# A change to a kernel

A Trainium2 kernel in Tile. Each change is traced through the code before it is run; then its result is given, and at the end why.

## The inputs

From the reference program:

~~~python
D_MODEL = 1024
BATCH = 1
SEQ = 512
DEPTH = 2
MIX_HALF = D_MODEL // 2
GMLP_GROUPS = 4
GMLP_DIM = MIX_HALF // GMLP_GROUPS
GMLP_CHUNK = 128
HGRN_HEADS = 4
HGRN_DK = 128
HGRN_DV = MIX_HALF // HGRN_HEADS
HGRN_CHUNK = 32
A_WIDTH = GMLP_GROUPS * GMLP_DIM
B_KWIDTH = HGRN_HEADS * HGRN_DK
B_VWIDTH = HGRN_HEADS * HGRN_DV
MIX_SPLITS = (A_WIDTH, A_WIDTH, B_KWIDTH, B_KWIDTH, B_VWIDTH, B_VWIDTH)
MIX_IN = 2 * A_WIDTH + 2 * B_KWIDTH + 2 * B_VWIDTH
MIX_OUT = A_WIDTH + B_VWIDTH
RWKV_HEAD = 64
RWKV_HEADS = D_MODEL // RWKV_HEAD
RWKV_DECAY_LORA = 64
RWKV_AAA_LORA = 64
RWKV_GATE_LORA = 128
D_FF = ((8 * D_MODEL // 3 + 127) // 128) * 128
N_EXPERTS = 8
TOP_K = 2
D_FF_EXPERT = D_FF // 2
N_EVEN = (DEPTH + 1) // 2
N_ODD = DEPTH // 2
RMS_EPS = 1e-6
LN_EPS = 1e-5
GN_EPS = 64e-5
F32 = jnp.float32
kernel_name = 'hybrid_gmlp_hgrn2_rwkv7_moe'
_first_inputs = setup_inputs
_narrow_inputs = setup_inputs
~~~

The reference program's inputs, by name, type and shape:

~~~text
x: float32 [1, 512, 1024]
norm_mix_g: float32 [2, 1024]
norm_ffn_g: float32 [2, 1024]
norm_out_g: float32 [1024]
mix_w_in: float32 [1, 1024, 3072]
mix_w_out: float32 [1, 1024, 1024]
gmlp_norm_g: float32 [1, 4, 128]
gmlp_w_s: float32 [1, 4, 128, 128]
gmlp_b_s: float32 [1, 4, 128]
hgrn_lb_logits: float32 [2, 512]
hgrn_onorm_g: float32 [1, 128]
ffn_w_gate: float32 [1, 1024, 2816]
ffn_w_up: float32 [1, 1024, 2816]
ffn_w_down: float32 [1, 2816, 1024]
rwkv_mix: float32 [1, 6, 1024]
rwkv_w_r: float32 [1, 1024, 1024]
rwkv_w_k: float32 [1, 1024, 1024]
rwkv_w_v: float32 [1, 1024, 1024]
rwkv_w_o: float32 [1, 1024, 1024]
rwkv_w0: float32 [1, 1024]
rwkv_w1: float32 [1, 1024, 64]
rwkv_w2: float32 [1, 64, 1024]
rwkv_a0: float32 [1, 1024]
rwkv_a1: float32 [1, 1024, 64]
rwkv_a2: float32 [1, 64, 1024]
rwkv_g1: float32 [1, 1024, 128]
rwkv_g2: float32 [1, 128, 1024]
rwkv_k_k: float32 [1, 1024]
rwkv_k_a: float32 [1, 1024]
rwkv_r_k: float32 [1, 16, 64]
rwkv_ln_g: float32 [1, 1024]
rwkv_ln_b: float32 [1, 1024]
moe_router: float32 [1, 1024, 8]
moe_router_b: float32 [1, 8]
moe_w_gate: float32 [1, 8, 1024, 1408]
moe_w_up: float32 [1, 8, 1024, 1408]
moe_w_down: float32 [1, 8, 1408, 1024]
~~~

## The kernel

This version passes the check below. Parts that the changes do not touch are left out, as marked.

~~~python
from contextlib import ExitStack
import numpy as np
import concourse.bass as bass
import concourse.tile as tile
from concourse import mybir
F32 = mybir.dt.float32
F32R = mybir.dt.float32r
F16 = mybir.dt.float16
BF16 = mybir.dt.bfloat16
U32 = mybir.dt.uint32
I32 = mybir.dt.int32
AF = mybir.ActivationFunctionType
OP = mybir.AluOpType
PS = bass.MemoryType.PSUM
T = 512
D = 1024
KD = D // 128
NTT = T // 128
C = 64
NCH = T // C
NE = 8
FF = 11
CAP = 148
# ... lines 24 to 82 left out
class Trunk:
    def __init__(self, ctx, tc, I):
        self.ctx, self.tc, self.nc, self.I = ctx, tc, tc.nc, I
        nc = self.nc
        self.consts = ctx.enter_context(tc.tile_pool(name="consts", bufs=1))
        self.wp = ctx.enter_context(tc.tile_pool(name="weights", bufs=3))
        self.psp = ctx.enter_context(tc.tile_pool(name="psum", bufs=8, space=PS))
        self.tmp = ctx.enter_context(tc.tile_pool(name="tmp", bufs=5))
        self.small = ctx.enter_context(tc.tile_pool(name="small", bufs=2))
# ... lines 92 to 102 left out
        self.ident = c.tile([128, 128], F32, name="ident")
        nc.gpsimd.affine_select(self.ident, self.ones, pattern=[[-1, 128]], base=0, channel_multiplier=1,
                                compare_op=OP.is_equal, fill=0.0)
# ... lines 106 to 112 left out
    def ps(self):
        return self.psp.tile([128, 512], F32, name="ps")
    def t(self):
        return self.tmp.tile([128, T], F32, name="tmp", bufs=5)
    def weight(self, src):
        kt, m = src.shape[1], src.shape[2]
        raw = self.wp.tile([128, 1024], F32, name="wraw", bufs=3)[:, :kt * m]
        self.nc.sync.dma_start(raw, src.rearrange("p k c -> p (k c)"))
        return self.split_w(raw, kt)
    def split_w(self, raw, kt):
        nc = self.nc
        n = raw.shape[1]
        hi = self.wp.tile([128, 1024], F32R, name="whi", bufs=2)[:, :n]
        lo = self.wp.tile([128, 1024], F32R, name="wlo", bufs=2)[:, :n]
# ... lines 127 to 129 left out
    def split(self, pool, src, name, bufs):
        nc = self.nc
        hi = pool.tile([128, T], F32R, name=name + "_hi", bufs=bufs)
        lo = pool.tile([128, T], F32R, name=name + "_lo", bufs=bufs)
# ... lines 134 to 136 left out
    def mm_w(self, ps, w, x, k0, ktot):
        nc = self.nc
        hi, lo = w
# ... lines 140 to 145 left out
    def mm_x(self, pss, src, x):
        nc = self.nc
        nb, nk = src.shape[0], src.shape[2]
        for b in range(nb):
            hi, lo = self.weight(src[b])
# ... lines 151 to 167 left out
        ps = self.ps()
# ... lines 169 to 176 left out
        nc.scalar.activation(s, ms, AF.Sqrt, bias=eps[:, 0:1])
# ... lines 178 to 185 left out
        ps = self.ps()
        nc.tensor.matmul(ps, self.ones, d, start=True, stop=True)
# ... lines 188 to 198 left out
    def even_mixer(self):
        nc, tc, I = self.nc, self.tc, self.I
        with ExitStack() as ctx:
# ... lines 202 to 224 left out
            bs = p.tile([128, 4, 128], F32, name="bs")
# ... lines 226 to 236 left out
            for hh in range(4):
# ... lines 238 to 250 left out
                bc3 = bc.rearrange("p (c s) -> p c s", c=NCH)
                nc.vector.tensor_sub(bc3, b3, b3[:, :, C // 2 - 1:C // 2].to_broadcast([128, NCH, C]))
                ro = p.tile([128, NCH], F32, name="rho", bufs=4)
                nc.vector.tensor_add(ro[:, :NCH - 1], bc3[:, :NCH - 1, C - 1], b3[:, 1:, C // 2 - 1])
                nc.scalar.activation(ro[:, :NCH - 1], ro[:, :NCH - 1], AF.Exp)
                en = self.t()
                nc.scalar.activation(en, bc, AF.Exp, scale=-1.0)
                ep = p.tile([128, NCH, C], F32, name="ep", bufs=4)
                nc.scalar.activation(ep, bc3, AF.Exp)
                nc.vector.tensor_mul(kk, kk, en.rearrange("p (c s) -> p c s", c=NCH))
                k2 = p.tile([128, NCH - 1, C], F32, name="ks", bufs=4)
                nc.vector.tensor_mul(k2, kk[:, :NCH - 1], ro[:, :NCH - 1, None].to_broadcast([128, NCH - 1, C]))
                qd.append(ep)
                kd.append(kk)
                ks.append(k2)
                rho.append(ro)
            for hh in range(4):
                pq = self.ps()
                self.mm_w(pq, self.weight(I["w_q"][hh]), xg, 0, KD)
# ... lines 270 to 272 left out
                nc.vector.tensor_mul(qd[hh], qd[hh], q.rearrange("p (c s) -> p c s", c=NCH))
            pi = [self.ps() for _ in range(NTT)]
            self.mm_x(pi, I["w_i"], xg)
            vi = []
            for i in range(NTT):
                t = p.tile([128, 512], F32, name="tm", bufs=9)
                nc.scalar.activation(t, pi[i], AF.Copy, scale=r[:, i:i + 1])
                vi.append(t)
            sm = []
            for hp in range(2):
                ss = p.tile([128, 2, NTT, C], F32, name="sm", bufs=2)
                nc.gpsimd.memset(ss, 0.0)
                pss = self.ps().rearrange("p (a i s) -> p a i s", a=2, i=NTT)
                for a in range(2):
                    for c in range(NCH):
                        q0 = (c % 2) * 64
                        nc.tensor.matmul(pss[q0:q0 + 64, a, c // 2], kd[2 * hp + a][:, c], qd[2 * hp + a][:, c],
                                         start=True, stop=True)
                nc.vector.copy_predicated(ss, keep[:, None, None, :].to_broadcast([128, 2, NTT, C]).bitcast(U32), pss)
                sm += [ss[:, 0], ss[:, 1]]
            kst = []
            for hh in range(4):
                pt = self.ps().rearrange("p (i s) -> p i s", i=NTT)
                for i in range(NTT):
                    n = 2 if i < NTT - 1 else 1
                    nc.tensor.transpose(pt[:n * 64, i], ks[hh][:, 2 * i:2 * i + n].rearrange("p c s -> p (c s)"), self.ident)
                kt = p.tile([128, NTT, 128], F32, name="kst", bufs=4)
                nc.scalar.activation(kt[:, :NTT - 1], pt[:, :NTT - 1], AF.Copy)
                nc.scalar.activation(kt[:64, NTT - 1], pt[:64, NTT - 1], AF.Copy)
                kst.append(kt)
            po = [self.ps() for _ in range(NTT)]
            R = [None] * 4
            for c in range(NCH):
                i, q0 = c // 2, (c % 2) * 64
                if c < NCH - 1:
                    pinc = self.ps()
                for hh in range(4):
                    hs = slice(hh * 128, (hh + 1) * 128)
                    vc = vi[i][q0:q0 + 64, hs]
                    oc = po[i][q0:q0 + 64, hs]
                    if c:
                        nc.tensor.matmul(oc, qd[hh][:, c], R[hh], start=True, stop=False)
                    nc.tensor.matmul(oc, sm[hh][q0:q0 + 64, i], vc, start=not c, stop=True)
                    if c < NCH - 1:
                        nc.tensor.matmul(pinc[:, hs], kst[hh][q0:q0 + 64, i], vc, start=True, stop=True)
                        rn = p.tile([128, 128], F32, name="R", bufs=8)
                        if c:
                            nc.vector.scalar_tensor_tensor(rn, R[hh], rho[hh][:, c:c + 1], pinc[:, hs],
                                                           op0=OP.mult, op1=OP.add)
                        else:
                            nc.vector.tensor_copy(rn, pinc[:, hs])
# ... lines 324 to 327 left out
            for i in range(NTT):
# ... lines 329 to 333 left out
                oz.append(o)
# ... lines 335 to 337 left out
            for i in range(NTT):
                for hh in range(4):
                    hs = slice(hh * 128, (hh + 1) * 128)
                    nc.vector.tensor_scalar(oz[i][:, hs], oz[i][:, hs], ro[:, i * 4 + hh:i * 4 + hh + 1], None, op0=OP.mult)
            pv = [self.ps() for _ in range(NTT)]
# ... lines 343 to 345 left out
            for i in range(NTT):
                t = p.tile([128, 512], F32, name="tm", bufs=9)
                nc.scalar.activation(t, pv[i], AF.Gelu_apprx_tanh, scale=r[:, i:i + 1])
                for g in range(4):
                    st = p.tile([128, 6], F32, name="bn", bufs=4)
                    nc.vector.bn_stats(st, t[:, g * 128:(g + 1) * 128])
                    nc.vector.bn_aggr(mv[:, i * 4 + g], st)
                vn.append(t)
            rv = self.rsqrt(mv[:, :, 1], self.eps5, "lnv")
            for i in range(NTT):
                for g in range(4):
                    gs = slice(g * 128, (g + 1) * 128)
# ... lines 358 to 360 left out
            for g in range(4):
                pu = self.ps()
                self.mm_w(pu, self.weight(I["w_u"][g]), xg, 0, KD)
                u = self.t()
                nc.vector.tensor_mul(u, pu, rB)
                nc.scalar.activation(u, u, AF.Gelu_apprx_tanh)
                pm = self.ps()
                for i in range(NTT):
                    nc.tensor.matmul(pm[:, i * 128:(i + 1) * 128], vn[i][:, g * 128:(g + 1) * 128], wst[:, g],
                                     start=True, stop=True)
                m = self.t()
                nc.vector.scalar_tensor_tensor(m.rearrange("p (i s) -> p i s", i=NTT),
                                               pm.rearrange("p (i s) -> p i s", i=NTT), self.v("gnorm", g),
                                               bs[:, g:g + 1, :].to_broadcast([128, NTT, 128]), op0=OP.mult, op1=OP.add)
                nc.vector.tensor_mul(m, m, u)
                y.append(self.split(p, m, "y", KD))
            for hh in range(4):
                pz = self.ps()
                self.mm_w(pz, self.weight(I["w_z"][hh]), xg, 0, KD)
# ... lines 380 to 382 left out
                pt = self.ps()
                for i in range(NTT):
                    nc.tensor.transpose(pt[:, i * 128:(i + 1) * 128], oz[i][:, hh * 128:(hh + 1) * 128], self.ident)
                m = self.t()
                nc.vector.scalar_tensor_tensor(m, pt, self.v("onorm"), z, op0=OP.mult, op1=OP.mult)
                y.append(self.split(p, m, "y", KD))
            for n in range(KD):
                ps = self.ps()
                self.mm_w(ps, self.weight(I["w_mo"][n]), y, 0, KD)
                nc.vector.tensor_add(self.h[n], self.h[n], ps)
    def dense_ffn(self):
        nc, tc, I = self.nc, self.tc, self.I
        with ExitStack() as ctx:
            p = ctx.enter_context(tc.tile_pool(name="ffn", bufs=1))
# ... lines 397 to 400 left out
            for n in range(22):
                pg, pu = self.ps(), self.ps()
                self.mm_w(pg, self.weight(I["ffn_g"][n]), xg, 0, KD)
                self.mm_w(pu, self.weight(I["ffn_u"][n]), xg, 0, KD)
                s = self.t()
                nc.vector.tensor_mul(s, pg, rB)
                nc.scalar.activation(s, s, AF.Silu)
                u = self.t()
                nc.vector.tensor_mul(u, pu, rB)
                nc.vector.tensor_mul(u, u, s)
                y.append(self.split(p, u, "y", 22))
            for n in range(KD):
                ps = self.ps()
                for k0, k1 in ((0, 8), (8, 16), (16, 22)):
                    self.mm_w(ps, self.weight(I["ffn_d"][n, :, k0:k1]), y, k0, 22)
                nc.vector.tensor_add(self.h[n], self.h[n], ps)
    def rwkv(self, hpool):
        nc, tc, I = self.nc, self.tc, self.I
# ... lines 419 to 425 stand in the diff
        s_kb, s_xm, s_xn = ExitStack(), ExitStack(), ExitStack()
        kbp = pool(s_kb, "kb", Rt)
        xmp = pool(s_xm, "xm", Rt)
        xnp = pool(s_xn, "xn", Rt)
        def xm():
            return xmp.tile([128, T + 1], F32R, name="xm", bufs=20)
        hg = []
        for k in range(KD):
            t = self.t()
            nc.vector.tensor_scalar(t, self.h[k], self.v("g_mix1", k), None, op0=OP.mult)
            hi, lo = xm(), xm()
            nc.gpsimd.memset(hi[:, 0:1].bitcast(F32), 0.0)
            nc.gpsimd.memset(lo[:, 0:1].bitcast(F32), 0.0)
            nc.scalar.activation(hi[:, 1:], t, AF.Copy)
            nc.vector.tensor_sub(lo[:, 1:], t, hi[:, 1:].bitcast(F32))
            hg.append((hi, lo))
        for i in range(NTT):
            for b in range(2):
                pt = self.ps()
                for j in range(4):
                    nc.tensor.transpose(pt[:, j * 128:(j + 1) * 128], self.h[4 * b + j][:, i * 128:(i + 1) * 128], self.ident)
                t = self.t()
                if b:
                    nc.scalar.activation(t, pt, AF.Copy)
                else:
                    nc.vector.tensor_copy(t, pt)
# ... lines 452 to 457 left out
        for k in range(KD):
# ... lines 459 to 461 left out
            xn.append(t)
        hpool.close()
        s_r = ExitStack()
        rp = pool(s_r, "rwkv", L)
        omm = rp.tile([128, 48], F32, name="omm")
        nc.vector.tensor_scalar(omm, self.vec[:, VEC["mix"]], -1.0, 1.0, op0=OP.mult, op1=OP.add)
        omka = rp.tile([128, KD], F32, name="omka")
        nc.vector.tensor_scalar(omka, self.vec[:, VEC["k_a"]], -1.0, 1.0, op0=OP.mult, op1=OP.add)
        scanm = rp.tile([128, NCH, C], F32, name="scanm")
        nc.gpsimd.memset(scanm, 1.0)
        nc.gpsimd.memset(scanm[:, :, 0:1], 0.0)
        msk = rp.tile([128, 2, C], F32, name="msk")
        nc.gpsimd.memset(msk, 1.0)
        for q in range(2):
            for j in range(2):
                blk = msk[q * 64:q * 64 + 64, j]
                nc.gpsimd.affine_select(blk, blk, pattern=[[1, C]], base=-j, channel_multiplier=-1,
                                        compare_op=OP.is_ge, fill=0.0)
        bo = rp.tile([128, 128], F32, name="bo")
        nc.gpsimd.memset(bo, 0.0)
        ind2 = rp.tile([128, 2], F32, name="ind2")
        nc.gpsimd.memset(ind2, 0.0)
# ... lines 484 to 489 stand in the diff
        def lerp_w(src, groups, prev):
            raw = self.wp.tile([128, KD, 128], F32, name="wraw", bufs=3)
            nc.sync.dma_start(raw, src)
            s = self.wp.tile([128, KD, 128], F32, name="wraw", bufs=3)
            for i, c0, c1 in groups:
                m = (mixv if prev else omm)[:, i * 8:i * 8 + 8]
                nc.gpsimd.tensor_mul(s[:, :, c0:c1], raw[:, :, c0:c1], m[:, :, None].to_broadcast([128, KD, c1 - c0]))
            return self.split_w(s.rearrange("p k c -> p (k c)"), KD)
        def hidden(w, groups):
            ps = []
            for prev in (0, 1):
                hi, lo = lerp_w(I[w], groups, prev)
                p_ = self.ps()
                o = 1 - prev
                for k in range(KD):
                    xh, xl = hg[k]
                    nc.tensor.matmul(p_, hi[:, k], xh[:, o:o + T], start=(k == 0), stop=False)
                    nc.tensor.matmul(p_, hi[:, k], xl[:, o:o + T], start=False, stop=False)
                    nc.tensor.matmul(p_, lo[:, k], xh[:, o:o + T], start=False, stop=(k == KD - 1))
                t = self.t()
                nc.vector.tensor_mul(t, p_, rB[:, o:o + T])
                ps.append(t)
# ... lines 512 to 518 left out
        gh = self.split(rp, t, "gh", 1)
        hi2, lo2 = self.weight(I["wa2"])
        cum, al = [], []
        for n in range(KD):
            for q, dst, b in ((0, cum, "w0"), (1, al, "a0")):
                s = slice(64 * q, 64 * q + 64)
# ... lines 525 to 529 left out
                last = nc.scalar.activation(t, p_, AF.Sigmoid, bias=self.v(b, n))
                dst.append(t)
            nc.vector.tensor_tensor_scan(cum[n], scanm.rearrange("p c s -> p (c s)"), cum[n], 0.0, OP.mult, OP.add)
        def after(ins):
            tc.add_manual_dep(ins.ins, last.ins.name, mybir.DependencyInfo(mybir.DependencyClass.NoSync,
                              mybir.DependencyReason.DATA), reason="one table set at a time")
        def mixed(i, k):
            t = self.t()
            nc.scalar.activation(t, xn[k][:, :T], AF.Copy, scale=self.v("mix", i * 8 + k))
            x = self.t()
            nc.vector.scalar_tensor_tensor(x, xn[k][:, 1:], omm[:, i * 8 + k:i * 8 + k + 1], t,
                                           op0=OP.mult, op1=OP.add)
            hi, lo = xm()[:, :T], xm()[:, :T]
            nc.scalar.activation(hi, x, AF.Copy)
# ... lines 544 to 557 stand in the diff
            kk = self.t()
            nc.scalar.activation(kk, pk, AF.Copy, scale=self.v("k_k", n))
            sq = self.t()
            nc.scalar.activation(sq, kk, AF.Square)
            t = self.t()
            nc.vector.tensor_scalar(t, a, self.v("k_a", n), omka[:, n:n + 1], op0=OP.mult, op1=OP.add)
            nc.vector.tensor_mul(t, t, pk)
            pss = self.ps()
            nc.tensor.matmul(pss, bo, sq, start=True, stop=True)
            nc.vector.tensor_scalar(sq, pss, 1e-24, None, op0=OP.max)
# ... lines 568 to 574 stand in the diff
            for e in range(2):
                nc.vector.tensor_mul(kb[:, :, 3 * e], t4[:, :, e], ip4[:, :, e])
            nc.gpsimd.tensor_mul(a, a, kk)
            nc.vector.tensor_mul(kb[:, :, 1:3].rearrange("p i e s -> p i (e s)"), a.rearrange("p (i s) -> p i s", i=NTT),
                                 ip.rearrange("p (i s) -> p i s", i=NTT))
            kk4 = kk.rearrange("p (i e s) -> p i e s", i=NTT, e=2)
# ... lines 581 to 590 stand in the diff
            pr = self.ps()
            self.mm_w(pr, self.weight(I["w_r"][n]), xr, 0, KD)
            pr4 = pr.rearrange("p (i e s) -> p i e s", i=NTT, e=2)
            prod = self.t()
            pd4 = prod.rearrange("p (i e s) -> p i e s", i=NTT, e=2)
            for e in range(2):
                nc.vector.tensor_mul(RK[n][:, :, 3 * e], pr4[:, :, e], P[n][:, :, e])
                nc.vector.scalar_tensor_tensor(pd4[:, :, e], RK[n][:, :, 3 * e], self.v("r_k", n), KB[n][:, :, 3 * e],
                                               op0=OP.mult, op1=OP.mult)
            for i in range(NTT):
                nc.tensor.matmul(pbon[:, i, 2 * n:2 * n + 2], prod[:, i * 128:(i + 1) * 128], ind2, start=True, stop=True)
        bon = rp.tile([128, NTT, 16], F32, name="bon")
        nc.vector.tensor_copy(bon, pbon[:, :, :16])
        xv = [mixed(3, k) for k in range(KD)]
        s_xn.close()
        for hf in range(NH):
            pv = [self.ps() for _ in range(NTT)]
            self.mm_x(pv, I["w_vv"][hf], xv)
            for i in range(NTT):
                t = self.t()
                nc.scalar.activation(t, pv[i], AF.Copy)
                nc.sync.dma_start(v_d[i * 128:(i + 1) * 128, hf * 512:(hf + 1) * 512], t)
# ... lines 613 to 649 stand in the diff
            nc.gpsimd.memset(N, 0.0)
            nc.gpsimd.memset(N.rearrange("p a b -> p (a b)")[:, 0:1024:33], -1.0)
            for j in range(31):
                m, w = 31 - j, j + 1
                t = ivp.tile([128, 256], F32, name="pr", bufs=1)[:, :m * w].rearrange("p (a b) -> p a b", a=m)
                nc.vector.tensor_mul(t, A[:, j + 1:, j:j + 1].to_broadcast([128, m, w]),
                                     N[:, j:j + 1, :w].to_broadcast([128, m, w]))
                nc.vector.tensor_sub(N[:, j + 1:, :w], N[:, j + 1:, :w], t)
            NTc = ivp.tile([128, 32, 32], F32, name="A", bufs=1)
# ... lines 659 to 791 stand in the diff
            pg = self.ps()
            ts = slice(i * 128, (i + 1) * 128)
            w = [z.rearrange("p k c -> p (k c)")[:, cs] for z in g2]
            nc.tensor.matmul(pg, gh[0][:, ts], w[0], start=True, stop=False)
# ... lines 796 to 811 stand in the diff
            for i in range(NTT):
                nc.tensor.transpose(pt[:, i * 128:(i + 1) * 128], Y[i, n // 4][:, (n % 4) * 128:(n % 4 + 1) * 128], self.ident)
            pts.append(pt)
        s_sc.close()
        s_r.close()
        self.open_mw()
# ... lines 818 to 823 stand in the diff
    def open_mw(self):
        st = ExitStack()
        self.mw = st.enter_context(self.tc.tile_pool(name="moew", bufs=1, side="left", reuse_waits="tile"))
        self.eraw = []
        self.mw_close = st.close
    def bcast_load(self, pool, src, off, n, name):
        t = pool.tile([128, n], F32, name=name, bufs=1)
        self.nc.sync.dma_start(t, bass.AP(tensor=src.tensor, offset=src.offset + off, ap=[[0, 128], [1, n]]))
        return t
    def moe(self, out, yy, stop=False):
        nc, tc, I = self.nc, self.tc, self.I
        ys_d = tc.dram_tile([SLOTS, D], F32, name="ys_d")
        X = mybir.AxisListType.X
        L, Rt = "left", "right"
        st = ExitStack()
        def pool(name, side, **kw):
            return st.enter_context(tc.tile_pool(name=name, bufs=1, side=side, reuse_waits="tile", **kw))
        kp = pool("keep", Rt)
        p = pool("moe", Rt)
        def w_load(j):
            raw = self.mw.tile([128, 1024], F32, name="eraw", bufs=MW)
            nc.sync.dma_start(raw, I["e_w"][j // NP, j % NP])
            self.eraw.append(raw)
        ht = [kp.tile([128, D], F32, name="ht", bufs=NTT) for _ in range(NTT)]
# ... lines 848 to 851 left out
        nc.vector.tensor_mul(gr, gr, self.vec[:, VEC["g_ffn1"]][:, :, None].to_broadcast([128, KD, NE]))
        rb = self.bcast_load(p, I["router_b"], 0, NE, "rb")
        gB = self.bcast_load(p, I["rows"], 0, D, "gB")
        oB = self.bcast_load(kp, I["rows"], D, D, "oB")
# ... lines 856 to 865 left out
        nc.vector.tensor_reduce(gm[:, 0:1], self.vec[:, VEC["g_ffn1"]], axis=X, op=OP.max, apply_absolute_value=True)
        pgm = self.ps()
        nc.tensor.transpose(pgm[:1, :128], gm[:, 0:1], self.ident)
        nc.vector.tensor_reduce(gm[:1, 1:2], pgm[:1, :128], axis=X, op=OP.max)
# ... lines 870 to 875 left out
        nc.vector.reciprocal(ip2, p2)
# ... lines 877 to 887 left out
        small = lambda name, *s, dt=F32: kp.tile([128, *s], dt, name=name)
        ss = small("ss", NTT, 2)
        rk, rs = small("rk", NTT), small("rs", NTT)
        Lg, m8, i8 = small("Lg", NTT, NE), small("m8", NTT, 8), small("i8", NTT, 8, dt=U32)
        i2, oh = small("i2", NTT, 2), small("oh", NTT, 2, NE)
        sel, pos, posm = small("sel", NTT, NE, dt=BF16), small("pos", NTT, 2), small("posm", NTT, NE)
        po2 = small("po2", NTT, 2, NE)
        cnti = small("cnti", NE + 1, dt=I32)
        x16 = []
        def out_mm(hf, pss):
            for k in range(KD):
                hi, lo = (z[:, 0] for z in self.weight(I["w_oo"][k:k + 1].rearrange("k p c -> p k c")))
# ... lines 900 to 903 left out
                for a in range(2):
                    s = slice((2 * hf + a) * 128, (2 * hf + a + 1) * 128)
                    for z, w, first, last in ((yh, hi, k == 0, False), (yh, lo, False, False), (yl, hi, False, k == KD - 1)):
                        for b in range(2):
                            nc.tensor.matmul(pss[a][b], z[:, s], w[:, b * 512:(b + 1) * 512], start=first, stop=last)
        def route(hf, X0, X1, Z, pss):
            h2 = slice(2 * hf, 2 * hf + 2)
            for a in range(2):
                i = 2 * hf + a
                for b in range(2):
                    hs = ht[i][:, b * 512:(b + 1) * 512]
                    if pss:
                        nc.vector.tensor_add(hs, hs, pss[a][b])
                    junk = self.t()
                    nc.scalar.activation(junk, hs, AF.Square, accum_out=ss[:, i, b:b + 1])
                hT = []
                for b, Xb in enumerate((X0, X1)):
                    for j in range(4):
                        nc.tensor.transpose(Xb[:, j * 128:(j + 1) * 128], ht[i][:, b * 512 + j * 128:b * 512 + j * 128 + 128],
                                            self.ident)
                    t = self.t()
                    if b:
                        nc.scalar.activation(t, Xb, AF.Copy)
# ... lines 927 to 931 left out
            t = self.small.tile([128, 2], F32, name="mss")
            nc.vector.tensor_add(t, ss[:, h2, 0], ss[:, h2, 1])
            nc.scalar.activation(t, t, AF.Sqrt, bias=self.eps6[:, 0:1], scale=1.0 / D)
            nc.vector.reciprocal(rk[:, h2], t)
            for a in range(2):
                i = 2 * hf + a
                nc.vector.scalar_tensor_tensor(Lg[:, i], Z[:, a * NE:(a + 1) * NE], rk[:, i:i + 1], rb, op0=OP.mult, op1=OP.add)
# ... lines 939 to 941 left out
            for k in range(2):
                nc.vector.tensor_tensor(oh[:, h2, k], i2[:, h2, k:k + 1].to_broadcast([128, 2, NE]),
                                        io8[:, None, :].to_broadcast([128, 2, NE]), op=OP.is_equal)
            nc.vector.tensor_add(sel[:, h2], oh[:, h2, 0], oh[:, h2, 1])
            for a in range(2):
                i = 2 * hf + a
                q = Z[:, 64 + a * NE:64 + (a + 1) * NE]
                for b in range(i):
                    nc.tensor.matmul(q, oneb, sel[:, b], start=(b == 0), stop=False, skip_group_check=True)
                nc.tensor.matmul(q, tri, sel[:, i], start=(i == 0), stop=True, skip_group_check=True)
            if hf:
                for i in range(NTT):
                    nc.tensor.matmul(Z[:, 128:128 + NE], oneb, sel[:, i], start=(i == 0), stop=(i == NTT - 1),
                                     skip_group_check=True)
            pp = Z[:, 64:64 + 2 * NE].rearrange("p (a e) -> p a e", a=2)
            nc.vector.tensor_scalar(posm[:, h2], sel[:, h2], -1024.0, 1024.0, op0=OP.mult, op1=OP.add)
# ... lines 958 to 960 left out
            nc.vector.tensor_reduce(pos[:, h2], po2[:, h2], axis=X, op=OP.add)
            if hf:
                cnt = self.small.tile([128, NE + 1], F32, name="cnt")
                nc.vector.tensor_copy(cnt[:, :NE], Z[:, 128:128 + NE])
                nc.vector.tensor_reduce(cnt[:, NE:], cnt[:, :NE], axis=X, op=OP.max)
                nc.vector.tensor_copy(cnti, cnt)
            nc.vector.tensor_scalar(rs[:, h2], rk[:, h2], sx[:, 0:1], None, op0=OP.mult)
            for a in range(2):
                i = 2 * hf + a
                t = p.tile([128, D], F32, name="r4", bufs=3)
                nc.vector.scalar_tensor_tensor(t, ht[i], rs[:, i:i + 1], gB, op0=OP.mult, op1=OP.mult)
                x = p.tile([128, 2, D], F16, name="x16", bufs=NTT)
                nc.scalar.activation(x[:, 0], t, AF.Copy)
                nc.gpsimd.tensor_sub(x[:, 1], t, x[:, 0])
                x16.append(x)
        banks = lambda n: [self.ps() for _ in range(n)]
# ... lines 977 to 997 left out
        q = sq.enter_context(tc.tile_pool(name="experts", bufs=1, side=L, reuse_waits="tile"))
# ... lines 999 to 1017 left out
        src = small("src", 2, 2, NTT)
# ... lines 1019 to 1037 left out
        def gather(e):
# ... lines 1039 to 1043 left out
            for g in range(6):
# ... lines 1045 to 1051 left out
                src = ps[:, :m * CAP].rearrange("p (m c) -> p m c", m=m)
# ... lines 1053 to 1080 left out
        for e in range(NE):
# ... lines 1082 to 1110 left out
            while done < len(tiles) and sum(tiles[done]) <= (e + 1) * CAP:
                s, n = tiles[done]
                yr = p.tile([128, D], F32, name="r4", bufs=3)
                for b in range(2):
                    pt = self.ps()
# ... lines 1116 to 1142 left out
    def overflow(self, ht, oh, wgt, ovf, cnti, x16, isx, oB, out):
        nc, tc, I = self.nc, self.tc, self.I
        top = nc.values_load(cnti[0:1, NE:NE + 1], min_val=0, max_val=T)
        with tc.If(top > CAP):
            with tc.tile_pool(name="over", bufs=1, side="left") as p:
                go = p.tile([128, NTT, NE], F32, name="go")
                g2 = p.tile([128, NTT, 2], F32, name="g2")
# ... lines 1150 to 1155 left out
                for i in range(NTT):
                    t = p.tile([128, D], F32, name="r4", bufs=3)
                    nc.vector.tensor_add(t, x16[i][:, 0], x16[i][:, 1])
                    for k in range(KD):
                        pt = self.ps()[:, :128]
# ... lines 1161 to 1169 left out
        nc, I = self.nc, self.I
# ... lines 1171 to 1198 left out
def trunk(tc, I, out, stages=("mix", "ffn", "rwkv", "moe")):
    with ExitStack() as ctx:
# ... lines 1201 to 1206 left out
        hs = ExitStack()
# ... lines 1208 to 1232 left out
~~~

## The check

Each version is built for the chip and then run in the instruction-level simulator with its race detector on. The run must end, and the outputs must be finite and agree with the reference within bounds. A version can fail by a data race, a semaphore race, a deadlock, NaN or inf, wrong values, a read of memory that it has not written, or a refusal by the build. The simulator fills memory that was never written with NaN and refuses most reads of bytes that still belong to an earlier tile. Tile gives a tile its slot at its first write; tiles of one tag take their slots in the order in which the code first writes them, while other ready work may be reordered; a deadlock over slots is found when the kernel is built.

## Change 1, to the kernel above

~~~diff
--- before.py
+++ after.py
@@ -419,7 +419,7 @@
         NH = 2
         self.ht_d = tc.dram_tile([NTT, 128, D], F32, name="ht_d")
         v_d = tc.dram_tile([T, D], F32, name="v_d")
-        kbt_d = tc.dram_tile([NH, NCH, 128, 512], F32, name="kbt_d")
+        kbt_d = tc.dram_tile([NCH, NH, 128, 512], F32, name="kbt_d")
         L, Rt = "left", "right"
         pool = lambda st, name, side: st.enter_context(tc.tile_pool(name=name, bufs=1, side=side))
         DEC = float(np.exp(-0.5))
@@ -484,6 +484,8 @@
         for q in range(2):
             nc.gpsimd.memset(bo[q * 64:q * 64 + 64, q * 64:q * 64 + 64], 1.0)
             nc.gpsimd.memset(ind2[q * 64:q * 64 + 64, q:q + 1], 1.0)
+        eps_gn = rp.tile([128, 1], F32, name="eps_gn")
+        nc.gpsimd.memset(eps_gn, 64e-5)
         ln16 = rp.tile([128, 1], F32, name="ln16")
         nc.gpsimd.memset(ln16, 8.0 * float(np.log(2.0)))
         mixv = self.vec[:, VEC["mix"]]
@@ -544,14 +546,15 @@
             nc.gpsimd.tensor_sub(lo, x, hi.bitcast(F32))
             return hi, lo
         xk = [mixed(2, k) for k in range(KD)]
-        KB, RK, P, PE = [], [], [], []
+        PE = rp.tile([128, KD, NCH], F32, name="pe")
+        KBt = kbp.tile([128, KD, NTT, 4, C], F32, name="KB")
+        KB, RK, P = [KBt[:, n] for n in range(KD)], [], []
         for n in range(KD):
             ip = self.t()
             after(nc.scalar.activation(ip, cum[n], AF.Exp, scale=DEC))
             nc.scalar.activation(cum[n], cum[n], AF.Exp, scale=-DEC)
             p = cum[n].rearrange("p (c s) -> p c s", c=NCH)
-            pe = rp.tile([128, NCH], F32, name="pe", bufs=KD)
-            nc.vector.tensor_copy(pe, p[:, :, C - 1])
+            nc.gpsimd.tensor_copy(PE[:, n], p[:, :, C - 1])
             a = al[n]
             pk = self.ps()
             self.mm_w(pk, self.weight(I["w_k"][n]), xk, 0, KD)
@@ -568,7 +571,7 @@
             after(nc.scalar.activation(sq, sq, AF.Ln, scale=65536.0))
             nc.scalar.activation(sq, sq, AF.Exp, scale=-0.5, bias=ln16[:, 0:1])
             nc.vector.tensor_mul(kk, kk, sq)
-            kb = kbp.tile([128, NTT, 4, C], F32, name="KB", bufs=KD)
+            kb = KB[n]
             rk = rp.tile([128, NTT, 4, C], F32, name="RK", bufs=KD)
             t4 = t.rearrange("p (i e s) -> p i e s", i=NTT, e=2)
             ip4 = ip.rearrange("p (i e s) -> p i e s", i=NTT, e=2)
@@ -581,10 +584,8 @@
             p4 = p.rearrange("p (i e) s -> p i e s", i=NTT)
             nc.vector.tensor_mul(rk[:, :, 1:3, 1:], kk4[:, :, :, 1:], p4[:, :, :, :C - 1])
             nc.vector.tensor_copy(rk[:, :, 1:3, 0:1], kk4[:, :, :, 0:1])
-            KB.append(kb)
             RK.append(rk)
             P.append(p4)
-            PE.append(pe)
         xr = [mixed(0, k) for k in range(KD)]
         pbon = self.ps().rearrange("p (i h) -> p i h", i=NTT)
         for n in range(KD):
@@ -613,37 +614,53 @@
         s_xm.close()
         s_sc, s_inv = ExitStack(), ExitStack()
         scp = pool(s_sc, "scores", L)
-        ivp = pool(s_inv, "inverse", Rt)
+        ivp = pool(s_inv, "inverse", L)
         BS = [[None] * NCH for _ in range(NH)]
         AK = [[None] * NTT for _ in range(NH)]
-        NT, XA = [None] * NH, [None] * NH
-        def scores(hf):
-            X = ivp.tile([128, NTT, 8, 32], F32, name="X", bufs=2)
-            A21 = ivp.tile([128, NTT, 8, 32], F32, name="A21", bufs=2)
-            XA[hf] = X, A21
-            for c in range(NCH):
-                e, i = c % 2, c // 2
-                bs = scp.tile([128, 4, 2, C], F32, name="bs", bufs=16)
-                if e == 0:
-                    ak = scp.tile([128, 4, 2, C], F32, name="ak", bufs=8)
-                nat = slice(64 * e, 64 * e + 64)
-                q0 = 64 * (1 - e)
-                lo, hi = slice(q0, q0 + 32), slice(q0 + 32, q0 + 64)
-                for b in range(2):
-                    ps = self.ps().rearrange("p (h t) -> p h t", h=4)
-                    q = slice(64 * b, 64 * b + 64)
+        NT, XA = [None] * 2, [None] * 2
+        flat = "p i e s -> p (i e s)"
+        def scores(th):
+            X = ivp.tile([128, 2, 16, 32], F32, name="X", bufs=2)
+            A21 = ivp.tile([128, 2, 16, 32], F32, name="A21", bufs=2)
+            XA[th] = X, A21
+            for c in range(4 * th, 4 * th + 4):
+                for hf in range(NH):
+                    e, i = c % 2, c // 2
+                    bs = scp.tile([128, 4, 2, C], F32, name="bs", bufs=16)
+                    if e == 0:
+                        AK[hf][i] = scp.tile([128, 4, 2, C], F32, name="ak", bufs=8)
+                    ak = AK[hf][i]
+                    nat = slice(64 * e, 64 * e + 64)
+                    q0 = 64 * (1 - e)
+                    lo, hi = slice(q0, q0 + 32), slice(q0 + 32, q0 + 64)
+                    ps = [self.ps().rearrange("p (h t) -> p h t", h=4) for _ in range(2)]
                     for j in range(4):
-                        blk = lambda z: z[hf * 4 + j].rearrange("p i e s -> p (i e s)")[q, c * 128:(c + 1) * 128]
-                        nc.tensor.matmul(ps[:, j], blk(KB), blk(RK), start=True, stop=True)
-                    nc.scalar.activation(X[lo, i, b::2], ps[lo, :, lo], AF.Copy)
-                    nc.scalar.activation(X[hi, i, b::2], ps[hi, :, hi], AF.Copy)
-                    nc.scalar.activation(A21[lo, i, b::2], ps[lo, :, hi], AF.Copy)
-                    nc.vector.tensor_mul(ak[nat, :, b], ps[nat, :, q0:q0 + 64], msk[nat, 1:2, :].to_broadcast([64, 4, C]))
-                    nc.vector.tensor_mul(bs[:, :, b], ps[:, :, 64 * e:64 * e + 64], msk[:, 0:1, :].to_broadcast([128, 4, C]))
-                BS[hf][c] = bs.rearrange("p a b t -> p (a b) t")
-                AK[hf][i] = ak.rearrange("p a b t -> p (a b) t")
-        def invert(hf):
-            X = XA[hf][0].rearrange("p i h t -> p (i h) t")
+                        for b in range(2):
+                            q = slice(64 * b, 64 * b + 64)
+                            blk = lambda z: z[hf * 4 + j].rearrange(flat)[q, c * 128:(c + 1) * 128]
+                            nc.tensor.matmul(ps[b][:, j], blk(KB), blk(RK), start=True, stop=True)
+                    hs = slice(hf * 8, hf * 8 + 8)
+                    for b in range(2):
+                        h_ = slice(hf * 8 + b, hf * 8 + 8, 2)
+                        mb = msk[:, 0:1, :].to_broadcast([128, 4, C])
+                        ma = msk[nat, 1:2, :].to_broadcast([64, 4, C])
+                        nc.scalar.activation(X[lo, i % 2, h_], ps[b][lo, :, lo], AF.Copy)
+                        nc.scalar.activation(X[hi, i % 2, h_], ps[b][hi, :, hi], AF.Copy)
+                        nc.scalar.activation(A21[lo, i % 2, h_], ps[b][lo, :, hi], AF.Copy)
+                        if th:
+                            nc.scalar.activation(bs[:, :, b], ps[b][:, :, 64 * e:64 * e + 64], AF.Copy)
+                            nc.scalar.activation(ak[nat, :, b], ps[b][nat, :, q0:q0 + 64], AF.Copy)
+                            nc.gpsimd.tensor_mul(bs[:, :, b], bs[:, :, b], mb)
+                            nc.gpsimd.tensor_mul(ak[nat, :, b], ak[nat, :, b], ma)
+                        else:
+                            nc.vector.tensor_mul(bs[:, :, b], ps[b][:, :, 64 * e:64 * e + 64], mb)
+                            nc.vector.tensor_mul(ak[nat, :, b], ps[b][nat, :, q0:q0 + 64], ma)
+                    BS[hf][c] = bs.rearrange("p a b t -> p (a b) t")
+                if e:
+                    for hf in range(NH):
+                        AK[hf][i] = AK[hf][i].rearrange("p a b t -> p (a b) t")
+        def invert(th):
+            X = XA[th][0].rearrange("p i h t -> p (i h) t")
             A = ivp.tile([128, 32, 32], F32, name="A", bufs=1)
             nc.vector.transpose(A, X.rearrange("p n t -> p t n"))
             N = ivp.tile([128, 32, 32], F32, name="N", bufs=1)
@@ -659,133 +676,140 @@
             nc.vector.transpose(NTc.rearrange("p n t -> p t n"), N)
             NNc = ivp.tile([128, 32, 32], F32, name="X", bufs=2)
             nc.vector.transpose(NNc.rearrange("p n s -> p s n"), N.rearrange("p t s -> p s t"))
-            nt = scp.tile([128, 32, 64], F32, name="nt", bufs=NH)
+            nt = scp.tile([128, 32, 64], F32, name="nt", bufs=2)
             for q in range(2):
                 a, b = slice(64 * q, 64 * q + 32), slice(64 * q + 32, 64 * q + 64)
                 nc.gpsimd.memset(nt[b, :, :32], 0.0)
                 nc.scalar.activation(nt[b, :, 32:], NTc[b], AF.Copy)
                 nc.scalar.activation(nt[a, :, :32], NTc[a], AF.Copy)
-            NT[hf] = nt
+            NT[th] = nt
             return NNc
-        def merge(hf, NNc):
-            A21 = XA[hf][1].rearrange("p i h t -> p (i h) t")
-            nt = NT[hf]
+        def merge(th, NNc):
+            A21 = XA[th][1].rearrange("p i h t -> p (i h) t")
+            nt = NT[th]
             G = ivp.tile([128, 32, 32], F32, name="N", bufs=1)
-            for b in range(2):
-                ns = slice(16 * b, 16 * b + 16)
-                pg = self.ps().rearrange("p (n s) -> p n s", n=16)
-                pm = self.ps().rearrange("p (n s) -> p n s", n=16)
-                for e in range(2):
-                    q0 = 64 * (1 - e)
-                    lo, hi = slice(q0, q0 + 32), slice(q0 + 32, q0 + 64)
-                    for n in range(16):
-                        nc.tensor.matmul(pg[hi, n], A21[lo, 16 * b + n], NNc[lo, 16 * b + n], start=True, stop=True)
-                    nc.scalar.activation(G[hi, ns], pg[hi], AF.Copy)
-                    for n in range(16):
-                        nc.tensor.matmul(pm[lo, n], G[hi, 16 * b + n], nt[hi, 16 * b + n, 32:], start=True, stop=True)
-                    nc.scalar.activation(nt[lo, ns, 32:], pm[lo], AF.Copy)
-        def flip(hf):
-            for c in range(NCH - 1):
-                pt = self.ps()
-                for j in range(4):
-                    nc.tensor.transpose(pt[:, j * 128:(j + 1) * 128],
-                                        KB[hf * 4 + j].rearrange("p i e s -> p (i e s)")[:, c * 128:(c + 1) * 128], self.ident)
-                kt = self.t()
-                nc.scalar.activation(kt, pt, AF.Copy)
-                nc.sync.dma_start(kbt_d[hf, c], kt)
+            S_ = [(b, e) for b in range(2) for e in range(2)]
+            part = {e: (slice(64 - 64 * e, 96 - 64 * e), slice(96 - 64 * e, 128 - 64 * e)) for e in range(2)}
+            pg = {k: self.ps().rearrange("p (n s) -> p n s", n=16) for k in S_}
+            for b, e in S_:
+                lo, hi = part[e]
+                for n in range(16):
+                    nc.tensor.matmul(pg[b, e][hi, n], A21[lo, 16 * b + n], NNc[lo, 16 * b + n], start=True, stop=True)
+                nc.scalar.activation(G[hi, 16 * b:16 * b + 16], pg[b, e][hi], AF.Copy)
+            pm = {k: self.ps().rearrange("p (n s) -> p n s", n=16) for k in S_}
+            for b, e in S_:
+                lo, hi = part[e]
+                for n in range(16):
+                    nc.tensor.matmul(pm[b, e][lo, n], G[hi, 16 * b + n], nt[hi, 16 * b + n, 32:], start=True, stop=True)
+                nc.scalar.activation(nt[lo, 16 * b:16 * b + 16, 32:], pm[b, e][lo], AF.Copy)
+        def flip(c, hf):
+            n4 = slice(hf * 4, hf * 4 + 4)
+            s_ = self.t().rearrange("p (n t) -> p n t", n=4)
+            blk = KBt[:, n4].rearrange("p n i e s -> p n (i e s)")[:, :, c * 128:(c + 1) * 128]
+            nc.gpsimd.tensor_mul(s_, blk, PE[:, n4, c:c + 1].to_broadcast([128, 4, 128]))
+            pt = self.ps()
+            for j in range(4):
+                nc.tensor.transpose(pt[:, j * 128:(j + 1) * 128], s_[:, j], self.ident)
+            kt = self.t()
+            nc.scalar.activation(kt, pt, AF.Copy)
+            nc.sync.dma_start(kbt_d[c, hf], kt)
         scores(0)
         nn0 = invert(0)
         scores(1)
-        flip(0)
+        for c in range(NCH - 1):
+            for hf in range(NH):
+                flip(c, hf)
+        s_kb.close()
         merge(0, nn0)
-        nn1 = invert(1)
-        flip(1)
-        merge(1, nn1)
-        s_inv.close()
-        s_kb.close()
-        s_s = ExitStack()
-        sp = pool(s_s, "scan", Rt)
-        rows = I["ln_gb"]
-        lng = self.bcast_load(sp, rows, 0, D, "lng")
-        lnb = self.bcast_load(sp, rows, D, D, "lnb")
-        g2 = self.weight(I["g2"])
-        S = [None] * KD
+        s_s, s_b = ExitStack(), ExitStack()
+        sp = s_s.enter_context(tc.tile_pool(name="scan", bufs=1, side=Rt, reuse_waits="tile"))
         Y = {}
-        Sb = [[sp.tile([128, 128], F32, name=f"S{n}_{j}", bufs=1) for j in range(2)] for n in range(KD)]
-        for n in range(KD):
-            for j in range(2):
-                nc.gpsimd.memset(Sb[n][j], 0.0)
-        def step(hf, c):
+        Sb = [sp.tile([128, KD, 128], F32, name="S", bufs=2) for _ in range(2)]
+        for j in range(2):
+            for q in range(2):
+                nc.gpsimd.memset(Sb[j][64 * q:64 * q + 64, :, 64 - 64 * q:128 - 64 * q], 0.0)
+        SP = [[None] * NCH for _ in range(NH)]
+        st = {}
+        def step1(hf, c):
             e, i = c % 2, c // 2
             nat, opp = slice(64 * e, 64 * e + 64), slice(64 * (1 - e), 64 * (1 - e) + 64)
-            vu = sp.tile([128, 512], F32, name="vu", bufs=5)
+            vu = sp.tile([128, 512], F32, name="vu", bufs=4)
             nc.sync.dma_start(vu[nat], v_d[c * 64:(c + 1) * 64, hf * 512:(hf + 1) * 512])
+            kt = None
             if c < NCH - 1:
-                kt = sp.tile([128, 512], F32, name="kt", bufs=5)
-                nc.sync.dma_start(kt, kbt_d[hf, c])
+                kt = sp.tile([128, 512], F32, name="kt", bufs=4)
+                nc.sync.dma_start(kt, kbt_d[c, hf])
             pyz = self.ps()
+            for hd in range(8):
+                hs = slice(hd * 64, hd * 64 + 64)
+                nc.tensor.matmul(pyz[opp, hs], AK[hf][i][nat, hd], vu[nat, hs], start=(hd == 0), stop=False,
+                                 skip_group_check=True)
             if c:
                 for j in range(4):
                     n = hf * 4 + j
-                    nc.tensor.matmul(pyz[:, j * 128:(j + 1) * 128],
-                                     RK[n].rearrange("p i e s -> p (i e s)")[:, c * 128:(c + 1) * 128], S[n],
-                                     start=(j == 0), stop=False, skip_group_check=True)
-            for hd in range(8):
-                hs = slice(hd * 64, hd * 64 + 64)
-                nc.tensor.matmul(pyz[opp, hs], AK[hf][i][nat, hd], vu[nat, hs], start=(c == 0 and hd == 0), stop=False,
-                                 skip_group_check=True)
+                    nc.tensor.matmul(pyz[:, j * 128:(j + 1) * 128], RK[n].rearrange(flat)[:, c * 128:(c + 1) * 128],
+                                     Sb[(c - 1) % 2][:, n], start=False, stop=False, skip_group_check=True)
             z = sp.tile([128, 512], F32, name="z", bufs=2)
             nc.scalar.activation(z[opp], pyz[opp], AF.Copy)
+            st[hf] = e, i, nat, opp, vu, kt, pyz, z
+        def step2(hf, c):
+            e, i, nat, opp, vu, kt, pyz, z = st[hf]
             pu = self.ps()
             for hd in range(8):
                 hs = slice(hd * 64, hd * 64 + 64)
-                nc.tensor.matmul(pu[opp, hs], NT[hf][opp, i * 8 + hd], z[opp, hs], start=True, stop=True)
+                nc.tensor.matmul(pu[opp, hs], NT[i // 2][opp, (i % 2) * 16 + hf * 8 + hd], z[opp, hs], start=True, stop=True)
             nc.vector.tensor_copy(vu[opp], pu[opp])
-            if c < NCH - 1:
-                pst = self.ps()
-                for j in range(4):
-                    n = hf * 4 + j
-                    js = slice(j * 128, (j + 1) * 128)
-                    if c:
-                        s_ = sp.tile([128, 128], F32, name="SP", bufs=4)
-                        nc.scalar.activation(s_, S[n], AF.Copy, scale=PE[n][:, c:c + 1])
-                    nc.tensor.matmul(pst[:, js], kt[:, js], vu[:, js], start=True, stop=True)
-                    for q in range(2):
-                        d = slice(64 * q, 64 * q + 64)
-                        o = Sb[n][c % 2][d, d]
-                        src = pst[d, j * 128 + 64 * q:j * 128 + 64 * q + 64]
-                        if c:
-                            nc.vector.scalar_tensor_tensor(o, src, PE[n][d, c:c + 1], s_[d, d], op0=OP.mult, op1=OP.add)
-                        else:
-                            nc.vector.tensor_scalar(o, src, PE[n][d, c:c + 1], None, op0=OP.mult)
-                    S[n] = Sb[n][c % 2]
+        def step3(hf, c):
+            e, i, nat, opp, vu, kt, pyz, z = st[hf]
+            if c == NCH - 1:
+                return
+            n4 = slice(hf * 4, hf * 4 + 4)
+            pst = self.ps()[:, :256].rearrange("p (n v) -> p n v", n=4)
+            for hd in range(8):
+                j, q = divmod(hd, 2)
+                nc.tensor.matmul(pst[64 * q:64 * q + 64, j], kt[:, hd * 64:hd * 64 + 64], vu[:, hd * 64:hd * 64 + 64],
+                                 start=True, stop=True)
+            S = Sb[c % 2]
+            for q in range(2):
+                d = slice(64 * q, 64 * q + 64)
+                o = S[d, n4, d]
+                if c:
+                    nc.vector.tensor_add(o, pst[d], SP[hf][c][d])
+                else:
+                    nc.vector.tensor_copy(o, pst[d])
+            if c < NCH - 2:
+                s_ = SP[hf][c + 1] = sp.tile([128, 4, 64], F32, name="SP", bufs=2)
+                for q in range(2):
+                    d = slice(64 * q, 64 * q + 64)
+                    nc.gpsimd.tensor_mul(s_[d], S[d, n4, d], PE[d, n4, c + 1:c + 2].to_broadcast([64, 4, 64]))
+        def step4(hf, c):
+            e, i, nat, opp, vu, kt, pyz, z = st[hf]
             for hd in range(8):
                 hs = slice(hd * 64, hd * 64 + 64)
                 nc.tensor.matmul(pyz[nat, hs], BS[hf][c][:, hd], vu[:, hs], start=(c == 0 and hd == 0), stop=True,
                                  skip_group_check=True)
             if e == 0:
-                Y[i, hf] = sp.tile([128, 512], F32, name="Y", bufs=NTT * NH)
+                Y[i, hf] = (sp if i < 2 else sb).tile([128, 512], F32, name="Y", bufs=4)
             nc.scalar.activation(Y[i, hf][nat], pyz[nat], AF.Copy)
         def norm(i, hf):
             yf = Y[i, hf]
             y = yf.rearrange("p (h d) -> p h d", h=8)
             cs = slice(hf * 512, (hf + 1) * 512)
-            v = sp.tile([128, 512], F32, name="vt", bufs=2)
+            v = sb.tile([128, 512], F32, name="vt", bufs=2)
             nc.sync.dma_start(v, v_d[i * 128:(i + 1) * 128, cs])
             v3 = v.rearrange("p (h d) -> p h d", h=8)
             nc.gpsimd.tensor_mul(v3, v3, bon[:, i, hf * 8:hf * 8 + 8, None].to_broadcast([128, 8, 64]))
             nc.gpsimd.tensor_add(v, v, lnb[:, cs])
-            st = self.small.tile([128, 8], F32, name="gst")
-            nc.vector.tensor_reduce(st, y, axis=mybir.AxisListType.X, op=OP.add)
-            nc.vector.tensor_scalar(st, st, 1.0 / 64, None, op0=OP.mult)
-            nc.vector.tensor_sub(y, y, st[:, :, None].to_broadcast([128, 8, 64]))
+            st_ = self.small.tile([128, 8], F32, name="gst")
+            nc.vector.tensor_reduce(st_, y, axis=mybir.AxisListType.X, op=OP.add)
+            nc.vector.tensor_scalar(st_, st_, 1.0 / 64, None, op0=OP.mult)
+            nc.vector.tensor_sub(y, y, st_[:, :, None].to_broadcast([128, 8, 64]))
             var = self.small.tile([128, 8], F32, name="gvar")
             sq = self.t()
             nc.scalar.activation(sq, yf, AF.Square)
             nc.vector.tensor_reduce(var, sq.rearrange("p (h d) -> p h d", h=8), axis=mybir.AxisListType.X, op=OP.add)
-            nc.vector.tensor_scalar(var, var, 1.0 / 64, 64e-5, op0=OP.mult, op1=OP.add)
-            nc.scalar.activation(var, var, AF.Ln)
-            nc.scalar.activation(var, var, AF.Exp, scale=-0.5)
+            nc.scalar.activation(var, var, AF.Sqrt, scale=1.0 / 64, bias=eps_gn[:, 0:1])
+            nc.vector.reciprocal(var, var)
             nc.vector.tensor_mul(y, y, var[:, :, None].to_broadcast([128, 8, 64]))
             nc.gpsimd.tensor_mul(yf, yf, lng[:, cs])
             nc.vector.tensor_add(yf, yf, v)
@@ -796,16 +820,29 @@
             nc.tensor.matmul(pg, gh[0][:, ts], w[1], start=False, stop=False)
             nc.tensor.matmul(pg, gh[1][:, ts], w[0], start=False, stop=True)
             nc.vector.tensor_mul(yf, yf, pg)
-        LAG = 2
-        for c in range(NCH + LAG):
-            if c < NCH:
-                step(0, c)
-                if c % 2:
-                    norm(c // 2, 0)
-            if c >= LAG:
-                step(1, c - LAG)
-                if (c - LAG) % 2:
-                    norm((c - LAG) // 2, 1)
+        def steps(c):
+            for f in (step1, step2, step3, step4):
+                for hf in range(NH):
+                    f(hf, c)
+        for c in range(4):
+            steps(c)
+        nn1 = invert(1)
+        merge(1, nn1)
+        s_inv.close()
+        sb = s_b.enter_context(tc.tile_pool(name="scan2", bufs=1, side=Rt, reuse_waits="tile"))
+        lng = self.bcast_load(sb, I["ln_gb"], 0, D, "lng")
+        lnb = self.bcast_load(sb, I["ln_gb"], D, D, "lnb")
+        g2 = self.weight(I["g2"])
+        for c in range(4, NCH):
+            steps(c)
+            if c < 6:
+                norm(c - 4, 0)
+                norm(c - 4, 1)
+            elif c == 6:
+                norm(2, 0)
+                norm(2, 1)
+        norm(3, 0)
+        norm(3, 1)
         pts = []
         for n in range(KD):
             pt = self.ps()
@@ -818,6 +855,7 @@
         s_out = ExitStack()
         yp = s_out.enter_context(tc.tile_pool(name="yout", bufs=1, side=L, reuse_waits="tile"))
         yy = [self.split(yp, pt, "y", KD) for pt in pts]
+        s_b.close()
         s_s.close()
         self.y_close = s_out.close
         return yy
~~~

### Trace

**Step 1. Hunks in order.**
- `kbt_d` swaps its first two dims to `[NCH, NH, ...]`.
- `eps_gn` is a new [128,1] constant in `rp`.
- `PE` becomes one tile [128,8,8], filled on GpSimd. `KBt` is one tile [128,8,4,4,64], with `KB[n]` as views; the appends are removed.
- `ivp` moves to the left side. `scores/invert/merge` are indexed by token half `th`, with 2 i's × 16 heads instead of 4 × 8. For `th=1` the masks go to GpSimd after a copy.
- `merge` holds four `pg` and then four `pm` banks.
- `flip` scales KB by `PE` before the transpose.
- `step` splits into step1..step4. S is packed into two tiles, SP is precomputed, `pst` is [128,4,64], and the first matmuls into `pyz` change order.
- `norm` uses Sqrt and reciprocal, with pool `sb`.
- The driver runs four chunks, then invert(1)/merge(1), opens `scan2`, and runs the other four. `s_b.close()` is added.

**Step 2. `kbt_d`.** The write is `dma_start(kbt_d[c, hf], kt)` for c 0..6, hf 0..1. The read is `dma_start(kt, kbt_d[c, hf])` under `c < NCH - 1`. The largest index is [6,1] in [8,2]. Indices and names agree.

**Step 3. `PE` and `KBt`.** `nc.gpsimd.tensor_copy(PE[:, n], p[:, :, C - 1])` reads SBUF `cum[n]` after its Exp; [128,8] goes to [128,8]. GpSimd touches no PSUM here. `kb = KB[n]` is [128,4,4,64], as before. Slots 0 and 3 are written by `kb[:, :, 3 * e]` and slots 1,2 by `kb[:, :, 1:3]`, so all of `KBt` is written before `flip`. Its size is 8·4096 = 32768 bytes, equal to the eight old tiles.

**Step 4. Does the state recurrence survive?** Old: S_c = PE_c·pst + PE_c·S_(c-1). New: `flip` multiplies KB by `PE[:, n4, c:c+1]`, per channel partition, so pst already holds the PE_c factor. `SP[hf][c + 1] = S * PE[c+1]` is added at c+1. For c=0 there is only `tensor_copy(o, pst[d])`. For c=1, SP[1] was built at c=0. For c=6, SP[6] was built at c=5, since 5 < 6. At c=7 step3 returns. The algebra matches.

**Step 5. Diagonal blocks.** For hd=5, j=2 and q=1: `kt[:, 320:384]` holds the channels of head 5 and `vu[:, 320:384]` its values. The output is `pst[64:128, 2]`, 64 columns. `S[d, n4, d]` takes the same diagonal block. The memset zeroes partitions 0..63 × columns 64..127 and partitions 64..127 × columns 0..63, so the block that a matmul reads is fully written. Each pst group is one matmul with start=True, so a cleared bit of a neighbour does no harm.

**Step 6. Head index.** In `scores`, `X[lo, i % 2, h_]` has h_ = hf·8+b, step 2, so head = hf·8 + 2j + b. The reader uses `NT[i // 2][opp, (i % 2) * 16 + hf * 8 + hd]`. For i=3, hf=1, hd=7 the index is 31 of 32. NT[1] is first needed at c=4 (i=2), after merge(1). Each `AK` tile gets both nat halves before its rearrange at e=1. These close.

**Step 7. Slots.** `SP` has 2 bufs: c=0 fills both, and at c=1 hf=0 reads SP[0][1] before SP[0][2] takes the slot. `Y` has four tiles in `sp` (i<2) and four in `sb`. `vu` and `kt` use two per chunk out of 4. In PSUM, a chunk takes pyz×2, pu×2, pst×2 = 6 of 8. `merge` takes four `pg`, evacuated one by one, then four `pm`. No cycle appears.

**Step 8. Pools and space.** Left closes inverse, scores, rwkv; right closes scan2, then scan. Both are LIFO. Old scan was 63488 bytes. The new scan is 8192+8192+8192+4096+2048+8192 = 38912, beside inverse 25600, for 64512. That is 1 KiB more than the old peak of this phase. The base lies in unprinted lines, so no total can be formed and some risk remains.

**Step 9. Which matmul opens `pyz`?** The removed code began, for c>0, with `RK` matmuls over all 128 partitions, `start=(j == 0)`. The new first writer is `matmul(pyz[opp, hs], AK..., start=(hd == 0), stop=False)`, on 64 partitions. After it comes `matmul(pyz[:, j * 128:(j + 1) * 128], ..., start=False)` on 128 partitions.

The Trainium skill's PSUM page says that `first_mm` clears written-bits for the whole 2 KiB bank, but only on the 32-partition quadrants that the matmul writes. Elsewhere a matmul without it adds where the bit is set.

Chunk 0: e=0, opp=64..127. AK opens opp, there is no RK matmul, and step4 opens nat with `start=(c == 0 and hd == 0)`. This is correct.

Chunk 1: e=1, nat=64..127, opp=0..63. AK hd=0 clears quadrants 0 and 1. RK then writes 0..127 with start=False, and nothing clears quadrants 2 and 3. Step4 has start=False, since c is not 0. The nat half therefore opens on whatever bits the bank's last user left.

**Step 10. Can those bits happen to be clear?** The bank's earlier users are `pm`, `pg`, the flip transposes, `pu`, `pst` or an older `pyz`. Each ends in a matmul that sets bits over its columns. A flip's last fp32 transpose leaves columns 384..511 set in all quadrants. A later `pm[1,0]` in such a bank touches only partitions 64..95. An older `pyz` of chunk c ends with step4 writing hd=7 on its nat rows with start=False, leaving bits set. Across chunks 1..7 and both halves, a bank with clear bits on all nat quadrants each time is not available. No memset precedes either.

**Step 11. Effect.** `nc.scalar.activation(Y[i, hf][nat], pyz[nat], AF.Copy)` takes stale partial sums plus the true rows. The opp rows, and so z, vu and S, remain correct, because AK opened opp. The stale data are finite values of earlier tiles, so `norm` gives finite but wrong Y. A simulator could instead count the accumulation as a read of another tile's bytes; that is the alternative form of this same fault.

**Step 12. Rest.** In `norm`, Sqrt with scale 1/64 and bias `eps_gn` = 64e-5, then reciprocal, equals the old Ln/Exp rsqrt. norm(2) at c=6 follows chunk 5, and norm(3) follows chunk 7. `lng` and `lnb` are loaded before c=4. GpSimd operands in `scores(1)` and `step3` are all SBUF.

**Step 13. Forecast.** The one established fault is the uncleared nat half of `pyz` for every c from 1 to 7, present on every schedule. It should surface as finite wrong outputs, with refusal of a stale read as second candidate and a build space refusal as a lesser one.

Verdict before the run: it gives wrong values (chance of passing: 12 in 100).

### Result

The version read memory that it had not written, or went out of bounds.

~~~text
RuntimeError: Attempt to read data for psum tensor ps_6786 (id: 237) accessed memory that's potentially conflicting with
  - ps_6605 (line 114, 
~~~

## Trying a fix

Step 9 found it: the `RK` matmuls, `start=False` for c from 1 to 7, reach the `nat` rows that no matmul opened. `ps_6786` would be such a `pyz` and `ps_6605` an earlier bank user; line 114 stands in the cut part naming `ps_6605`.

~~~diff
--- before.py
+++ after.py
@@ -748,6 +748,8 @@
                 for j in range(4):
                     n = hf * 4 + j
-                    nc.tensor.matmul(pyz[:, j * 128:(j + 1) * 128], RK[n].rearrange(flat)[:, c * 128:(c + 1) * 128],
-                                     Sb[(c - 1) % 2][:, n], start=False, stop=False, skip_group_check=True)
+                    for rows, first in ((opp, False), (nat, j == 0)):
+                        rk = RK[n].rearrange(flat)[:, c * 128 + rows.start:c * 128 + rows.stop]
+                        nc.tensor.matmul(pyz[rows, j * 128:(j + 1) * 128], rk, Sb[(c - 1) % 2][:, n],
+                                         start=first, stop=False, skip_group_check=True)
             z = sp.tile([128, 512], F32, name="z", bufs=2)
             nc.scalar.activation(z[opp], pyz[opp], AF.Copy)
~~~

The `opp` rows stay opened by `AK` and are added to. The `nat` rows are now opened by their own `j == 0` matmul, which clears their two quadrants over the bank and leaves `opp` alone, so `step4` adds to true sums. `AK` still goes first. Four more matmuls per chunk and half take no tile. The build already accepted the space and slots; a value or race fault later in the run is the remaining risk. Chance of passing: 85 in 100.

The patched version passed the check.

The pass confirms that opening the `nat` rows is enough for this check; the patched version was not run on a chip. The patch cures the fault and adds no wait. It gives up nothing of the change, since `AK` still comes first, but each 128-row `RK` matmul becomes two of 64 rows for c from 1 to 7. Another place to mend is the order in `step1`: `RK` first with `start=(j == 0)`, and `AK` opening only at c=0.

## Why change 1 failed

The PSUM page of the Trainium skill gives the rule: a `first_mm` clears the written-bits of its bank only in the quadrants that it writes, and a matmul without it adds where a bit is set. Before the change, the `RK` matmul with `start=(j == 0)` came first and spanned all four quadrants. By that rule a chip would add stale sums into the nat rows silently where bits are set, so it is harmed too (not run).

The trace in hindsight. Step 13 misranked the outcome: "finite wrong outputs, with refusal of a stale read as second candidate". Step 11 likewise let the run reach `norm`. The stated check refuses a read of bytes that belong to an earlier tile, and an accumulate onto a set bit is such a read, so the run stops before any value is compared.

How many columns are stale depends on the bank's last user. In `pu`, every hd has `start=True`, so each clears its quadrants' bits again; in the half it writes, only columns 448..511 stay set. Stale sums thus arise only where bits remain, as after an older `pyz`, whose accumulating matmuls leave all 512 columns set.

Step 9 decides the case and holds.

To carry over. When accumulating matmuls into one PSUM bank are reordered, check that an earlier start covers every quadrant that later `start=False` matmuls write, or that a memset to 0.0 precedes them there. If neither holds and written-bits may be set, forecast the checker's stale-read refusal ahead of wrong values.
